# A change to a kernel

A Trainium2 kernel in Tile for eight cores. Each change is traced through the code before it is run; then its result is given, and at the end why.

## The inputs

From the reference program:

~~~python
D_MODEL = 1024
BATCH = 1
SEQ = 512
DEPTH = 2
RET_HEADS = 4
RET_QK_W = D_MODEL // 2
RET_V_W = D_MODEL
RET_QK_DIM = RET_QK_W // RET_HEADS
RET_V_DIM = RET_V_W // RET_HEADS
RET_CHUNK = 128
ROPE_BASE = 10000.0
SB_HEADS = 8
SB_W = D_MODEL // 2
SB_HEAD_DIM = SB_W // SB_HEADS
SB_BLOCK = 128
SSM_W = D_MODEL // 2
SSM_GROUP = 16
SSM_GROUPS = SSM_W // SSM_GROUP
SSM_STATE = 64
DT_MIN = 1e-3
DT_MAX = 1e-1
EPS = 1e-6
IN_SIZES = (RET_QK_W, RET_QK_W, RET_V_W, RET_V_W,
            SB_W, SB_W, SB_W, SB_W,
            SSM_W, SSM_W,
            D_MODEL, D_MODEL, D_MODEL)
IN_W = sum(IN_SIZES)
kernel_name = "hybrid_retention_stickbreak_s5_gated"
F32 = jnp.float32
_drawn_inputs = setup_float32
def setup_float32(seed: int = 0) -> dict:
    key = jax.random.key(0)
    ks = jax.random.split(key, 24)
    L = DEPTH
    def nrm(k, shape, std):
        return jax.random.normal(k, shape, F32) * std
    def gain(k, shape):
        return 1.0 + 0.05 * jax.random.normal(k, shape, F32)
    n_idx = jnp.arange(SSM_STATE, dtype=F32)
    a_re = -0.5 + 0.01 * jax.random.normal(ks[8], (L, SSM_GROUPS, SSM_STATE), F32)
    a_im = math.pi * n_idx + 0.01 * jax.random.normal(ks[9], (L, SSM_GROUPS, SSM_STATE), F32)
    log_dt = jax.random.uniform(ks[10], (L, SSM_GROUPS), F32, math.log(DT_MIN), math.log(DT_MAX))
    return {
        "x": jax.random.normal(ks[0], (BATCH, SEQ, D_MODEL), F32),
        "norm_g": gain(ks[1], (L, D_MODEL)),
        "w_in": nrm(ks[2], (L, D_MODEL, IN_W), D_MODEL ** -0.5),
        "ret_q_norm": gain(ks[3], (L, RET_QK_DIM)),
        "ret_k_norm": gain(ks[4], (L, RET_QK_DIM)),
        "ret_out_norm": gain(ks[5], (L, RET_V_W)),
        "sb_q_norm": gain(ks[6], (L, SB_HEAD_DIM)),
        "sb_k_norm": gain(ks[7], (L, SB_HEAD_DIM)),
        "ssm_a_re": a_re,
        "ssm_a_im": a_im,
        "ssm_log_dt": log_dt,
        "ssm_b_re": nrm(ks[11], (L, SSM_GROUPS, SSM_STATE, SSM_GROUP), (2 * SSM_GROUP) ** -0.5),
        "ssm_b_im": nrm(ks[12], (L, SSM_GROUPS, SSM_STATE, SSM_GROUP), (2 * SSM_GROUP) ** -0.5),
        "ssm_c_re": nrm(ks[13], (L, SSM_GROUPS, SSM_GROUP, SSM_STATE), SSM_STATE ** -0.5),
        "ssm_c_im": nrm(ks[14], (L, SSM_GROUPS, SSM_GROUP, SSM_STATE), SSM_STATE ** -0.5),
        "ssm_d": nrm(ks[15], (L, SSM_W), 1.0),
        "ssm_w_glu": nrm(ks[16], (L, SSM_W, SSM_W), SSM_W ** -0.5),
        "ssm_b_glu": nrm(ks[17], (L, SSM_W), 0.01),
        "proj_a": nrm(ks[18], (L, RET_V_W, D_MODEL), RET_V_W ** -0.5),
        "proj_b": nrm(ks[19], (L, SB_W, D_MODEL), SB_W ** -0.5),
        "proj_c": nrm(ks[20], (L, SSM_W, D_MODEL), SSM_W ** -0.5),
        "w_out": nrm(ks[21], (L, D_MODEL, D_MODEL), D_MODEL ** -0.5),
    }
def setup_float32(seed=0):
    import zlib
    import numpy as np
    out = dict(_drawn_inputs(seed))
    spreads = {}
    factors = {'ret_q_norm': 2.697,
     'sb_q_norm': 8.0,
     'sb_k_norm': 7.893,
     'ssm_a_re': 64.0,
     'ssm_a_im': 34.568,
     'ssm_log_dt': 35.36,
     'ssm_b_re': 49.016,
     'ssm_b_im': 48.352,
     'ssm_c_re': 48.824,
     'ssm_c_im': 49.096,
     'ssm_b_glu': 61.674}
    for name, (base, spread) in spreads.items():
        noise = np.random.default_rng([zlib.crc32(name.encode()), seed]).standard_normal(out[name].shape)
        drawn = base * np.exp(spread * noise) if base else spread * noise
        out[name] = __import__('jax').numpy.asarray(drawn.astype(out[name].dtype))
    for name, factor in factors.items():
        out[name] = (out[name] * factor).astype(out[name].dtype)
    return out
def setup_inputs():
    return {k: jnp.asarray(v).astype(jnp.bfloat16) for k, v in setup_float32(0).items()}
~~~

## The kernel

This version passes the check below. Parts that the changes do not touch are left out, as marked.

~~~python
import math
from contextlib import ExitStack
import ml_dtypes
import numpy as np
import concourse.bass as bass
from concourse import mybir
F32 = mybir.dt.float32
BF = mybir.dt.bfloat16
I32 = mybir.dt.int32
AF = mybir.ActivationFunctionType
OP = mybir.AluOpType
EPS = 1e-6
RG = [list(range(8))]
EIGHT = ("core_a", "core_b", "hbm")
S = 512
MAGIC = 12582912.0
TWO_PI = 6.283185
def input_shard_spec():
    return {
        "ssm_a_re": (None, EIGHT, None),
        "ssm_a_im": (None, EIGHT, None),
        "ssm_log_dt": (None, EIGHT),
        "ssm_b_re": (None, EIGHT, None, None),
        "ssm_b_im": (None, EIGHT, None, None),
        "ssm_c_re": (None, EIGHT, None, None),
        "ssm_c_im": (None, EIGHT, None, None),
        "ssm_d": (None, EIGHT),
        "ret_out_norm": (None, EIGHT),
    }
def _bf(a):
    return np.ascontiguousarray(np.asarray(a, np.float64).astype(np.float32).astype(ml_dtypes.bfloat16))
# ... lines 32 to 41 left out
    kd = np.exp(-lg[:, None] * (np.arange(S)[None, :] + 1)) * 128.0 ** -0.5
    kd = kd.reshape(4, 4, 128).transpose(0, 2, 1)
# ... lines 44 to 72 left out
def kernel(tc, ins, outs):
    nc = tc.nc
    V, A, PE, G = nc.vector, nc.scalar, nc.tensor, nc.gpsimd
    cst = _constants()
    dr = {k: nc.inline_tensor(v, name="cst_" + k) for k, v in cst.items()}
    ORDERED = {mybir.EngineType.SP, mybir.EngineType.PE, mybir.EngineType.Activation, mybir.EngineType.DVE, mybir.EngineType.Pool}
# ... lines 79 to 84 left out
    ):
        def psum(name):
            return pp.tile([128, 512], F32, tag="p", name=name)
        def psumb(name):
            return pp.tile([128, 1024], BF, tag="p", name=name)
        DEP = mybir.DependencyInfo(mybir.DependencyClass.Sync, mybir.DependencyReason.DATA)
        chain = []
        depth = [4]
        def after(ins, on):
            tc.add_manual_dep(ins.ins, on.ins.name, DEP, reason="pacing")
        def ld(out, in_, gate=None, paced=True):
            i = nc.sync.dma_start(out=out, in_=in_)
            if gate is not None:
                after(i, gate)
            if paced and len(chain) >= depth[0]:
                after(i, chain[-depth[0]])
            chain.append(i)
            return i
        xf = wp.tile([128, 4, 1024], BF, tag="w_o", name="xf")
        xin = ins["x"][0].rearrange("(b p) c -> b p c", p=128)
        mats = cp.tile([128, 9, 128], BF, name="mats")
        mview = dr["mats"][:, :].rearrange("p (n c) -> p n c", c=128)
        ident, n1024, n128, n256, blk, pm, tri, mones, ident2 = (mats[:, i, :] for i in range(9))
        vg = cp.tile([16, 128], BF, name="vg")
# ... lines 109 to 115 left out
        iot = cp.tile([128, 208], F32, name="iot")
        nc.sync.dma_start(out=iot[:], in_=dr["iot"][:, :])
        vt = cp.tile([64, 128], BF, name="vt")
        V.memset(vt[:], 0.0)
        ldt = cp.tile([1, 8], BF, name="ldt")
        one_row = cp.tile([1, 128], BF, name="one_row")
# ... lines 122 to 134 left out
        bn = cp.tile([128, 2, 8, 16], BF, name="bn")
        cn = cp.tile([64, 2, 2, 2, 64], BF, name="cn")
        def load_params():
            for ri, nm in enumerate(("re", "im")):
                for d in range(2):
                    ld(bn[64 * d:64 * d + 64, ri], ins["ssm_b_" + nm][:, :, :, :].rearrange("l g p m -> p (l g) m"))
                ld(cn[:, :, ri, 0, :], ins["ssm_c_" + nm][:, :, :, :].rearrange("l g m p -> (g m) l p"))
        diag = iot[:, 144:208]
        cosk = cp.tile([128, 2, 512], BF, name="cosk")
        cosq = cp.tile([128, 2, 512], BF, name="cosq")
        kd = cp.tile([128, 4], F32, name="kd")
        xr = cp.tile([64, 1024], BF, name="xr")
        def load_win(l, parts, gate=None, paced=True):
            w = win[l]
            def sec(t, c0, off, n):
                ld(t[:, :, c0:c0 + n], ins["w_in"][l, :, bass.ds(off, n)].rearrange("(k p) c -> p k c", p=128), gate, paced)
            def til(nm, n):
                w[nm] = wp.tile([128, 8, n], BF, name=f"w_{nm}{l}", tag=f"w_{nm}" + ("" if nm == "g" else str(l)))
                return w[nm]
# ... lines 154 to 178 left out
        def load_late(l, sec, til):
            sec(til("rz", 128), 0, pid * 128 + 2048, 128)
            if l == 0:
                ld(xr[:], ins["x"][0, bass.ds(pid * 64, 64), :])
            sec(til("g", 384), 0, pid * 384 + 6144, 384)
            sec(til("sz", 64), 0, pid * 64 + 4608, 64)
        def load_proj(l, parts=("glu", "b", "c", "a", "o"), w=None, gate=None):
            w = {} if w is None else w
            for nm, src, n in (("glu", "ssm_w_glu", 512), ("b", "proj_b", 1024), ("c", "proj_c", 1024), ("a", "proj_a", 1024), ("o", "w_out", 1024)):
                if nm not in parts:
                    continue
                if nm in "ao":
                    w[nm] = wp.tile([128, 8, 1024], BF, tag="w_" + nm, name="w_" + nm)
# ... lines 192 to 194 left out
                else:
                    w[nm] = wp.tile([128, 4, n], BF, tag="w_" + nm, name="w_" + nm)
# ... lines 197 to 201 left out
        def permute_glu(w):
            w["glup"] = wp.tile([128, 4, 512], BF, tag="w_glup", name="w_glup")
            for k in range(4):
                G.tensor_copy(w["glup"][:, k].rearrange("p (o r q) -> p o r q", o=4, q=16), w["glu"][:, k].rearrange("p (r o q) -> p o r q", o=4, q=16))
# ... lines 206 to 209 left out
        EXPLN = "natural_log_exp_and_others"
        SILU = "silu_and_others"
        A.preload_act_table_set(EXPLN)
        one = iot[:, 78:79]
        eps = cp.tile([128, 1], F32, name="eps")
        V.memset(eps[:], EPS)
        def rsqrt(out, in_):
            n = out.shape[0]
            A.activation(out, in_, AF.Ln, bias=eps[0:n])
            A.activation(out, out, AF.Exp, scale=-0.5)
        def T(shape, name, dt=F32):
            return cp.tile(shape, dt, name=name)
        cols = cp.tile([128, 64], F32, name="cols")
        dt_ = T([128, 8], "dt")
        ar, ai = T([128, 8, 9], "ar"), T([128, 8, 9], "ai")
        rsc = T([128, 2, 4, 64], "rsc")
        rho = T([128, 4], "rho")
        bbr, bbi = T([128, 8, 16], "bbr"), T([128, 8, 16], "bbi")
        cT = T([128, 2, 2, 64], "cT", BF)
        cTn = T([128, 2, 64], "cTn", BF)
        u = T([128, 8, 64], "u", BF)
        KD = T([128, 8, 64], "KD", BF)
        DD = T([128, 64], "DD", BF)
        CO = T([128, 2, 8, 2, 64], "CO", BF)
        H = T([128, 2, 2, 65], "H", BF)
        RH = T([128, 2, 2, 64], "RH")
        def load_cols_a():
            V.tensor_copy(vt[32:48, 64:128], vt[32:48, 0:64])
            pva = psumb("pva")
            PE.transpose(pva[:, 0:16], vt[32:48, :], ident[32:48, 32:48])
            A.activation(cols[:, 32:48], pva[:, 0:16], AF.Copy)
        def load_cols():
            pvt = psumb("pvt")
            PE.transpose(pvt[:, 0:32], vt[0:32, :], ident[0:32, 0:32])
            A.activation(cols[:, 0:32], pvt[:, 0:32], AF.Copy)
            A.activation(cols[:, 20:22], pvt[:, 20:22], AF.Copy, scale=0.375)
        def load_dt():
            pld = psum("pld")
            PE.matmul(pld[:, 0:8], lhsT=one_row[:], rhs=ldt[:], start=True, stop=True)
            A.activation(dt_[:], pld[:, 0:8], AF.Exp)
        gcol = cp.tile([128, 16], F32, name="gcol")
        HT0 = sp.tile([128, 8, 512], BF, tag="HT", name="HT0")
        ss = cp.tile([128, 4], F32, name="ss")
        rr = cp.tile([128, 4], F32, name="rr")
        def stat(b):
            jk = wp.tile([128, 1024], F32, tag=("w_b", "w_a")[b % 2], name="jk")
            if b % 2 == 0:
                A.activation(jk[:], xf[:, b], AF.Square, accum_out=ss[:, b:b + 1])
            else:
                V.scalar_tensor_tensor(jk[:], xf[:, b], 1.0, xf[:, b], OP.mult, OP.mult, accum_out=ss[:, b:b + 1])
        def rnorm(b):
            A.activation(rr[:, b:b + 1], ss[:, b:b + 1], AF.Ln, bias=eps[:], scale=1.0 / 1024)
            A.activation(rr[:, b:b + 1], rr[:, b:b + 1], AF.Exp, scale=-0.5)
        def scale(b):
            hr = wp.tile([128, 1024], BF, tag=("w_c", "w_glu", "w_g", "w_glup")[b], name="hr")
            V.tensor_scalar(hr[:], xf[:, b], rr[:, b:b + 1], None, OP.mult)
            return hr
        def tr(hr):
            pt = psumb("pt")
            for ct in range(8):
                PE.transpose(pt[:, ct * 128:(ct + 1) * 128], hr[:, ct * 128:(ct + 1) * 128], ident)
            return pt[:].rearrange("p (c t) -> p c t", t=128)
        def evac(b, pt3, nv):
            if nv:
                V.tensor_mul(HT0[:, 0:nv, b * 128:(b + 1) * 128], pt3[:, 0:nv], gcol[:, 0:nv].unsqueeze(2).to_broadcast([128, nv, 128]))
            for ct in range(nv, 8):
                A.activation(HT0[:, ct, b * 128:(b + 1) * 128], pt3[:, ct], AF.Copy, scale=gcol[:, ct:ct + 1])
        def warm(n, rhs=xf[:, 0, 0:512]):
            pw = psum("pw")
            for i in range(n):
                PE.matmul(pw[:], lhsT=ident, rhs=rhs, start=i == 0, stop=i == n - 1)
        def norm_gather(xh):
            pss = psum("pss")
            xg, sq = [], []
            for h in range(2):
                q_ = sp.tile([128, 4, 64], BF, tag=f"nsq{h}", name="nsq")
                A.activation(q_[:], xh[h][:], AF.Square)
                for ct in range(4):
                    PE.matmul(pss[:, 0:64], lhsT=n1024, rhs=q_[:, ct, :], start=h == 0 and ct == 0, stop=h == 1 and ct == 3)
                g_ = sp.tile([128, 4, 64], F32, tag=("gs", "rb")[h], name="xg")
                V.tensor_mul(g_[:], xh[h][:], gcol[:, 8 + 4 * h:12 + 4 * h].unsqueeze(2).to_broadcast([128, 4, 64]))
                xg.append(g_)
            r = sp.tile([128, 64], F32, tag="nr", name="nr")
            rsqrt(r[:], pss[:, 0:64])
            HT = sp.tile([128, 8, 8, 64], BF, tag="HT", name="HT")
            with tc.collective(replica_groups=RG, shared_outs=[HT[:, 0:4], HT[:, 4:8]], sems=2) as cc:
                hs = sp.tile([128, 8, 64], BF, tag="hs", name="hs")
                for h in range(2):
                    c4 = slice(4 * h, 4 * h + 4)
                    V.tensor_mul(hs[:, c4], xg[h][:], r[:].unsqueeze(1).to_broadcast([128, 4, 64]))
                    cc.remote_dma_broadcast_einops(HT[:, c4], hs[:, c4], remote_sem=cc.sems[h], repeat="R p c f -> S p c R f")
                for h in range(2):
                    cc.wait_inc(cc.sems[h], 16, acquire=[HT[:, 4 * h:4 * h + 4]])
            return HT[:].rearrange("p c r f -> p c (r f)")
        def param_pre():
# ... lines 305 to 308 left out
            def frac(out, in_, tmp):
                G.tensor_scalar(tmp, in_, MAGIC, MAGIC, OP.add, OP.subtract)
                G.tensor_sub(out, in_, tmp)
            f1, ft = T([128, 8], "f1"), T([128, 8], "ft")
            G.tensor_scalar(th[:], th[:], 1.0 / (2 * math.pi), None, OP.mult)
            frac(f1[:], th[:], ft[:])
            ang = T([128, 8, 19], "ang")
# ... lines 316 to 319 left out
            G.tensor_scalar(ang[:, :, 9:18], ang[:, :, 0:9], 0.25, None, OP.add)
            G.tensor_scalar(ang[:, :, 18:19], f1[:].unsqueeze(2), 0.5, None, OP.mult)
            angt = T([128, 8, 19], "angt")
            frac(ang[:], ang[:], angt[:])
            fs, xs = T([128, 4], "fs"), T([128, 4], "xs")
            for o, src in ((fs, f1), (xs, xx)):
                s4 = src[:].rearrange("p (a d) -> p a d", d=2)
                G.tensor_scalar(o[:], s4[:, :, 0], iot[:, 73:74], None, OP.mult)
                G.tensor_scalar(ft[:, 0:4], s4[:, :, 1], iot[:, 74:75], None, OP.mult)
                G.tensor_add(o[:], o[:], ft[:, 0:4])
            G.tensor_add(mg[:], mg[:], iot[:, 80:88].unsqueeze(2).to_broadcast([128, 8, 9]))
            return xx, xs, fs, ang, mg
        def param_rot(xx, xs, fs, ang, mg):
            rot = sp.tile([128, 2, 4, 64], F32, tag="pa2", name="rot")
            rott = sp.tile([128, 2, 4, 64], F32, tag="pa1", name="rott")
            iotk = iot[:, 9:73].unsqueeze(1).to_broadcast([128, 4, 64])
            V.tensor_mul(rot[:, 0], fs[:].unsqueeze(2).to_broadcast([128, 4, 64]), iotk)
            V.tensor_scalar(rot[:, 1], rot[:, 0], 0.25, None, OP.add)
            V.tensor_scalar(rott[:], rot[:], MAGIC, MAGIC, OP.add, OP.subtract)
            V.tensor_sub(rot[:], rot[:], rott[:])
            return xx, xs, ang, rot, mg
        def param_act(mid, xx, xs, ang, rot, mg):
            A.preload_act_table_set(SILU)
            tau = T([128, 8], "tau")
            A.activation(tau[:], xx[:], AF.Tanh, scale=0.5)
            sc = T([128, 8, 19], "sc")
            A.activation(sc[:], ang[:], AF.Sin, scale=TWO_PI)
            A.activation(rsc[:], rot[:], AF.Sin, scale=TWO_PI)
            mid()
            A.preload_act_table_set(EXPLN)
            A.activation(mg[:], mg[:], AF.Exp)
            A.activation(rho[:], xs[:], AF.Exp, scale=8.0)
            return xx, tau, sc, mg
        def param_inv():
            are, aim = cols[:, 32:40], cols[:, 40:48]
            t1, t2, t3 = T([128, 8], "t1"), T([128, 8], "t2"), T([128, 8], "t3")
            V.tensor_mul(t1[:], are, are)
            V.tensor_mul(t2[:], aim, aim)
            V.tensor_add(t3[:], t1[:], t2[:])
            V.reciprocal(t3[:], t3[:])
            return t1, t2, t3
        def param_post(inv, xx, tau, sc, mg):
            are, aim = cols[:, 32:40], cols[:, 40:48]
            t1, t2, t3 = inv
            em, e2, msk, den = T([128, 8], "em"), T([128, 8], "e2"), T([128, 8], "msk"), T([128, 8], "den")
            V.tensor_scalar(den[:], tau[:], -1.0, 1.0, OP.mult, OP.add)
            V.tensor_mul(msk[:], xx[:], xx[:])
            V.tensor_scalar(den[:], den[:], 0.05, None, OP.max)
# ... lines 368 to 371 left out
            V.tensor_mul(s2[:], sc[:, :, 18], sc[:, :, 18])
            V.scalar_tensor_tensor(em[:], tau[:], 2.0, den[:], OP.mult, OP.mult)
            V.tensor_scalar(e2[:], mg[:, :, 1], 1.0, None, OP.subtract)
            V.tensor_mul(ar[:], mg[:], sc[:, :, 9:18])
# ... lines 376 to 379 left out
            V.tensor_mul(t1[:], ai[:, :, 1], aim)
            V.scalar_tensor_tensor(nre[:], s2[:], -2.0, nr[:], OP.mult, OP.add)
            V.tensor_mul(t2[:], ai[:, :, 1], are)
            cr, ci = T([128, 8], "cr"), T([128, 8], "ci")
# ... lines 384 to 390 left out
        def param_bb(l, cr, ci):
            ls = slice(4 * l, 4 * l + 4)
            u1, u2 = T([128, 4, 16], f"u1{l}"), T([128, 4, 16], f"u2{l}")
            br, bi = bn[:, 0, ls], bn[:, 1, ls]
            crb = cr[:, ls].unsqueeze(2).to_broadcast([128, 4, 16])
            cib = ci[:, ls].unsqueeze(2).to_broadcast([128, 4, 16])
            G.tensor_mul(u1[:], br, crb)
            G.tensor_mul(u2[:], bi, cib)
            G.tensor_sub(bbr[:, ls], u1[:], u2[:])
            G.tensor_mul(u1[:], bi, crb)
            G.tensor_mul(u2[:], br, cib)
            G.tensor_add(bbi[:, ls], u1[:], u2[:])
        def param_c():
            pct = psumb("pct")
            for l in range(2):
                for ri in range(2):
                    PE.transpose(pct[:, (2 * l + ri) * 64:(2 * l + ri + 1) * 64], cn[:, l, ri].rearrange("p d c -> p (d c)"), ident[0:64, 0:64])
            V.tensor_copy(cT[:].rearrange("p a b c -> p (a b c)"), pct[:, 0:256])
            V.tensor_scalar(cTn[:], cT[:, :, 1, :], -1.0, None, OP.mult)
        def cm(l, E, outs, a, b, j0, op):
            ls = slice(4 * l, 4 * l + 4)
            sh = [128, 8, 4, 16]
            t = "ab"[E is G]
            a1 = sp.tile([128, 8, 64], F32, tag="p" + t + "1", name="pa1")
            a2 = sp.tile([128, 8, 64], F32, tag="p" + t + "2", name="pa2")
            for o, (x_, tab) in ((a1, a), (a2, b)):
                E.tensor_mul(o[:].rearrange("p n (g m) -> p n g m", m=16), x_.unsqueeze(1).to_broadcast(sh), tab[:, ls, j0:j0 + 8].rearrange("p g n -> p n g").unsqueeze(3).to_broadcast(sh))
            n = 64 // len(outs)
            for i, o in enumerate(outs):
                E.tensor_tensor(o, a1[:, :, n * i:n * i + n], a2[:, :, n * i:n * i + n], op)
        def param_W(l, ri, E):
            ls = slice(4 * l, 4 * l + 4)
            W = cp.tile([128, 8, 64], BF, name=f"W{ri}{l}", tag=f"W{ri}")
            t0, t1 = (ar, ai) if ri == 0 else (ai, ar)
            cm(l, E, [W[:]], (bbr[:, ls, :], t0), (bbi[:, ls, :], t1), 0, OP.add if ri else OP.subtract)
            return W
        def param_CO(l, ri, E):
            x_, c_i = (t.rearrange("p (g m) -> p g m", m=16) for t in ((cT[:, l, 0], cT[:, l, 1]) if ri == 0 else (cTn[:, l], cT[:, l, 0])))
            t0, t1 = ar, ai
            cm(l, E, [CO[:, ri, :, st, 32 * st:32 * st + 32] for st in range(2)], (x_, t0), (c_i, t1), 1, OP.subtract)
        def param_RH(l):
            for ri in range(2):
                G.tensor_copy(RH[:, ri], rho[:, 2 * l:2 * l + 2].unsqueeze(2).to_broadcast([128, 2, 64]))
            G.memset(RH[:, :, :, 0:1], 0.0)
        def params_mm(l, W):
            GIN = cp.tile([64, 2, 8, 128], BF, name=f"GIN{l}", tag="GIN")
            pg = [psumb("pgin0"), psumb("pgin1")]
            for ri in range(2):
                for n in range(8):
                    PE.transpose(pg[ri][0:64, n * 128:(n + 1) * 128], W[ri][:, n, :], ident)
            pk = psum("pkd")
            for d in range(8):
                PE.matmul(pk[0:64, d * 64:(d + 1) * 64], lhsT=W[0][:, d, :], rhs=cT[:, l, 0, :], start=True, stop=False)
                PE.matmul(pk[0:64, d * 64:(d + 1) * 64], lhsT=W[1][:, d, :], rhs=cTn[:, l, :], start=False, stop=True)
            A.activation(GIN[:, 0].rearrange("p n c -> p (n c)"), pg[0][0:64, :], AF.Copy)
            V.tensor_copy(GIN[:, 1].rearrange("p n c -> p (n c)"), pg[1][0:64, :])
            def kd_():
                V.tensor_mul(KD[0:64], pk[0:64, :].rearrange("p (n c) -> p n c", c=64), diag[0:64].unsqueeze(1).to_broadcast([64, 8, 64]))
                V.tensor_scalar(DD[0:64], ident[0:64, 0:64], cols[0:64, 24 + l:25 + l], None, OP.mult)
            l2 = slice(2 * l, 2 * l + 2)
            return dict(GIN=GIN, kd=kd_, c=rsc[:, 1, l2], s=rsc[:, 0, l2])
        prm = [None, None]
        pvg = psumb("pvg")
        PE.transpose(pvg[:, 0:16], vg[:], ident[0:16, 0:16])
        V.tensor_copy(gcol[:], pvg[:, 0:16])
        stat(0)
        rnorm(0)
        stat(1)
        warm(6)
        hr = [scale(0)]
        rnorm(1)
        load_dt()
        load_cols_a()
# ... lines 464 to 488 left out
        def layer(l, HT, xh):
            w = win[l]
            def proj_steps(nm, c0, n, out):
                def step(ct):
                    return PE.matmul(out, lhsT=w[nm][:, ct, c0:c0 + n], rhs=HT[:, ct, :], start=ct == 0, stop=ct == 7)
                return [lambda ct=ct: step(ct) for ct in range(8)]
            last = []
            def proj(nm, c0, n):
                p = psum("pj_" + nm)
                for f in proj_steps(nm, c0, n, p[0:n, :]):
                    last.append(f())
                return p
            rS = sp.tile([128, 4, 2, 64], BF, tag="rS", name="rS")
            rY = sp.tile([128, 4, 64], BF, tag="rY", name="rY")
            rA = sp.tile([128, 8, 64], BF, tag="rA", name="rA")
            rQ = sp.tile([128, 8, 64], BF, tag="rQ", name="rQ")
            rG = sp.tile([128, 8, 3, 64], BF, tag="rG", name="rG")
            stack = ExitStack()
            cc = stack.enter_context(tc.collective(replica_groups=RG, shared_outs=[rQ[:], rS[:], rY[:], rA[:], rG[:, :, 0:2], rG[:, :, 2:3]], sems=6))
            sA = sp.tile([128, 512], BF, tag="sA", name="sA")
            sQ = sp.tile([128, 512], BF, tag="sQ", name="sQ")
            sY = sp.tile([64, 8, 64], BF, tag="sY", name="sY")
            sS = sp.tile([64, 8, 2, 64], BF, tag="sS", name="sS")
            sG = sp.tile([128, 3, 512], BF, tag="sG", name="sG")
            sq = sp.tile([128, 512], BF, tag="sq", name="sq")
            kn = sp.tile([64, 512], BF, tag="kn", name="kn")
            gq = sp.tile([128, 1], F32, tag="gq", name="gq")
            qn = sp.tile([64, 512], BF, tag="qn", name="qn")
            rk4 = sp.tile([128, 4], F32, tag="rk4", name="rk4")
            sv = sp.tile([128, 4, 64], BF, tag="sv", name="sv")
            pvs = []
            def values(h):
                pv = psum("pv")
                for b in range(2):
                    tb = 2 * h + b
                    for ct in range(8):
                        PE.matmul(pv[:, b * 192:(b + 1) * 192], lhsT=HT[:, ct, tb * 128:(tb + 1) * 128], rhs=w["v"][:, ct, :], start=ct == 0, stop=ct == 7)
                pvs.append(pv)
            def values_sb(h):
                A.activation(sv[:, 2 * h:2 * h + 2, :], pvs[h][:, 0:384].rearrange("p (b c) -> p b c", b=2)[:, :, 128:192], AF.Copy)
            def qk1(nm, gc, p):
                sq = sp.tile([128, 512], BF, tag="rsq" + nm, name="rsq")
                A.activation(sq[:], p[:], AF.Square)
                g = sp.tile([128, 512], BF, tag="rg" + nm, name="rg")
                A.activation(g[:], p[:], AF.Copy, scale=cols[:, gc:gc + 1])
                return sq, g
            def qk2(nm, g, tab):
                pr = psum("prot")
                PE.matmul(pr[:], lhsT=pm, rhs=g[:], start=True, stop=True)
                a = sp.tile([128, 512], BF, tag="ra", name="ra")
                b = sp.tile([128, 512], BF, tag="rb", name="rb")
                c = sp.tile([128, 512], BF, tag="rc" + nm, name="rc")
                def vec():
                    V.tensor_mul(a[:], g[:], tab[:, 0, :])
                    V.tensor_mul(b[:], pr[:], tab[:, 1, :])
                    V.tensor_add(c[:], a[:], b[:])
                return c, vec
            cz = sp.tile([64, 512], F32, tag="cz", name="cz")
            def ssm_in():
                pcu = proj("cuz", 0, 128)
                A.activation(u[0:64], pcu[0:64, :].rearrange("p (c j) -> p j c", j=8), AF.Copy)
                A.activation(cz[:], pcu[64:128, :], AF.Copy)
            spb, ls, els, pzs, wts, sT = [], [], [], [], [], []
            def sb_scores(i):
                n = 512 - 128 * i
                p = psum("pz")
                PE.matmul(p[:, 0:n], lhsT=kn[:, 128 * i:128 * i + 128], rhs=qn[:, 128 * i:512], start=True, stop=True)
                az = sp.tile([128, n], F32, tag=f"az{i}", name="az")
                V.tensor_scalar(az[:], p[:, 0:n], rk4[:, i:i + 1], 30.0, OP.mult, OP.min)
                ls.append(az)
                pzs.append(p)
            def sb_exp(i):
                el = sp.tile([128, 512 - 128 * i], F32, tag=f"el{i}", name="el")
                A.activation(el[:], ls[i][:], AF.Exp)
                A.activation(el[:], el[:], AF.Ln, bias=one)
                els.append(el)
            def sb_soft(i):
                n = 512 - 128 * i
                s_ = sp.tile([128, n], BF, tag=f"sp{i}", name="spl")
                V.scalar_tensor_tensor(s_[:], pzs[i][:, 0:n], rk4[:, i:i + 1], els[i][:], OP.mult, OP.max)
                G.affine_select(s_[:, 0:128], s_[:, 0:128], [[1, 128]], OP.is_gt, 0.0, base=0, channel_multiplier=-1)
                spb.append(s_)
            def sb_sub(i):
                G.tensor_sub(ls[i][:], ls[i][:], els[i][:])
            def sb_after(i, p):
                n = 512 - 128 * i
                PE.matmul(p[:, 0:n], lhsT=tri, rhs=spb[i][:], start=True, stop=i == 3)
                for j in range(i + 1, 4):
                    PE.matmul(p[:, 128 * (j - i):n], lhsT=mones, rhs=spb[j][:], start=False, stop=j == 3)
            def sb_add(i, p):
                V.tensor_add(ls[i][:], ls[i][:], p[:, 0:512 - 128 * i])
            def sb_weight(i):
                wt = sp.tile([128, 512 - 128 * i], BF, tag=f"sp{i}", name="wt")
                A.activation(wt[:], ls[i][:], AF.Exp)
                G.affine_select(wt[:, 0:128], wt[:, 0:128], [[1, 128]], OP.is_gt, 0.0, base=0, channel_multiplier=-1)
                wts.append(wt)
            def ret_scores():
                for jb in range(4):
                    n = 512 - 128 * jb
                    p = psum("psc")
                    PE.matmul(p[:, 0:n], lhsT=kr[:, jb * 128:(jb + 1) * 128], rhs=qr[:, jb * 128:512], start=True, stop=True)
                    s_ = sp.tile([128, n], BF, tag=f"el{jb}", name="sT")
                    A.activation(s_[:], p[:, 0:n], AF.Copy)
                    G.affine_select(s_[:, 0:128], s_[:, 0:128], [[1, 128]], OP.is_ge, 0.0, base=0, channel_multiplier=-1)
                    sT.append(s_)
            qr = sp.tile([128, 512], BF, tag="qr", name="qr")
            v = sp.tile([128, 4, 128], BF, tag="v", name="v")
            def ssm_states():
                pX = [psum("pX0"), psum("pX1")]
                for ri in range(2):
                    for j in range(8):
                        for st in range(2):
                            g2 = slice(32 * st, 32 * st + 32)
                            PE.matmul(pX[st][:, ri * 64:ri * 64 + 64], lhsT=P["GIN"][g2, ri, 7 - j, :], rhs=u[g2, j, :], start=j == 0, stop=j == 7)
                return pX
            def ssm_scan(pX):
                m1 = sp.tile([128, 2, 2, 64], F32, tag="m1", name="m1")
                m2 = sp.tile([128, 2, 2, 64], F32, tag="m2", name="m2")
                Z = sp.tile([128, 2, 2, 64], F32, tag="Z", name="Z")
                gs = sp.tile([128, 2, 2, 64], F32, tag="gs", name="gs")
                for st in range(2):
                    X = pX[st][:, 0:128].rearrange("p (r k) -> p r k", r=2)
                    V.tensor_mul(m1[:, :, st], X, P["c"][:, st].unsqueeze(1).to_broadcast([128, 2, 64]))
                    V.tensor_mul(m2[:, 0, st], X[:, 1], P["s"][:, st])
                    V.tensor_mul(m2[:, 1, st], X[:, 0], P["s"][:, st])
                V.tensor_add(Z[:, 0], m1[:, 0], m2[:, 0])
                V.tensor_sub(Z[:, 1], m1[:, 1], m2[:, 1])
                fl = "p r s k -> p (r s k)"
                V.tensor_tensor_scan(gs[:].rearrange(fl), RH[:].rearrange(fl), Z[:].rearrange(fl), 0.0, OP.mult, OP.add)
                V.tensor_mul(m1[:], gs[:], P["c"].unsqueeze(1).to_broadcast([128, 2, 2, 64]))
                V.tensor_mul(m2[:, 0], gs[:, 1], P["s"])
                V.tensor_mul(m2[:, 1], gs[:, 0], P["s"])
                V.tensor_sub(H[:, 0, :, 1:65], m1[:, 0], m2[:, 0])
                V.tensor_add(H[:, 1, :, 1:65], m1[:, 1], m2[:, 1])
            pqk, prk = psum("pqk"), psum("prk")
            steps_q, steps = proj_steps("sqk", 0, 128, pqk[:]), proj_steps("rk", 0, 128, prk[:])
            first = [f() for f in steps_q[:4]]
# ... lines 626 to 630 left out
            def square_qk():
                A.activation(sq[:], pqk[:], AF.Square)
# ... lines 633 to 639 left out
            A.activation(kn[:], pqk[64:128, :], AF.Copy, scale=cols[64:128, 22 + l:23 + l])
            V.tensor_scalar(gq[0:64], cols[0:64, 22 + l:23 + l], 0.125, None, OP.mult)
            if l == 0:
                pcc = param_post(inv, *pact)
                param_RH(0)
            for f in steps[:4] if l == 0 else steps[4:]:
                f()
            pss = psum("psb")
            pst = psum("pst")
            PE.matmul(pss[0:64, :], lhsT=blk[0:64, 0:64], rhs=sq[0:64, :], start=True, stop=True)
            for i in range(4):
                PE.matmul(pst[:, i:i + 1], lhsT=sq[64:128, i * 128:(i + 1) * 128], rhs=blk[64:128, 64:65], start=True, stop=True)
            if l == 0:
                for f in steps[4:]:
                    f()
            r = sp.tile([64, 512], F32, tag="r", name="r")
            rsqrt(r[:], pss[0:64, :])
            rsqrt(rk4[:], pst[:, 0:4])
            V.scalar_tensor_tensor(qn[:], pqk[0:64, :], gq[0:64], r[:], OP.mult, OP.mult)
            if l == 0:
                param_bb(0, *pcc)
                param_c()
                P = [None, param_W(0, 1, G)]
            sqk, gk = qk1("rk", 18 + l, prk)
            prq = psum("prq")
            steps = proj_steps("rq", 0, 128, prq[:])
            for f in steps:
# ... lines 667 to 669 left out
            for jb in range(4):
                PE.matmul(pst[:, 4 + jb:5 + jb], lhsT=sqk[:, jb * 128:(jb + 1) * 128], rhs=n128[:, 0:1], start=True, stop=True)
            kr, vec_k = qk2("rk", gk, cosk)
            vec_k()
            sqq, gqq = qk1("rq", 16 + l, prq)
            rk = sp.tile([128, 4], F32, tag="rk", name="rk")
            rsqrt(rk[:], pst[:, 4:8])
            qc, vec_q = qk2("rq", gqq, cosq)
            psq = psum("psq")
            PE.matmul(psq[:], lhsT=n128, rhs=sqq[:], start=True, stop=True)
            for i in range(2):
                sb_exp(i)
# ... lines 682 to 687 left out
                sb_sub(i)
            values(1)
            sb_soft(2)
            sb_soft(3)
            if l == 0:
                P[0] = param_W(0, 0, V)
            rq = sp.tile([128, 512], BF, tag="rqn", name="rqn")
            rsqrt(rq[:], psq[:])
            vec_q()
            V.tensor_mul(qr[:], qc[:], rq[:])
            vs = sp.tile([128, 4], F32, tag="vs", name="vs")
            V.tensor_mul(vs[:], rk[:], kd[:])
            for tb in range(4):
                V.tensor_scalar(v[:, tb, :], pvs[tb // 2][:, (tb % 2) * 192:(tb % 2) * 192 + 128], vs[:, tb:tb + 1], None, OP.mult)
            ssm_in()
            values_sb(0)
            values_sb(1)
            if l == 0:
                param_CO(0, 1, G)
                param_CO(0, 0, G)
            pa4 = [psum("paf") for i in range(4)]
            for i in range(4):
                sb_after(i, pa4[i])
            for i in range(2):
                sb_add(i, pa4[i])
            P = params_mm(0, P) if l == 0 else prm[l]
            for i in range(2, 4):
                sb_add(i, pa4[i])
            for i in range(4):
                sb_weight(i)
            ret_scores()
            permute_glu(wpr[l])
            pX = ssm_states()
            ssm_scan(pX)
            if l == 0:
                P["kd"]()
            A.preload_act_table_set(SILU)
            def a2a(i, dst, src, pat):
                cc.remote_dma_broadcast_einops(dst, src, remote_sem=cc.sems[i], rearrange=pat, sizes={"k": 4} if "k" in pat else None)
            kp = "R (k p) S f -> S (R p) k f"
            hp = "R p S f -> S p R f"
            srz = sp.tile([128, 512], F32, tag="srz", name="srz")
            y2 = sp.tile([64, 512], F32, tag="y2", name="y2")
            ssz = sp.tile([64, 512], F32, tag="ssz", name="ssz")
            sqo = sp.tile([128, 512], BF, tag="sq", name="sqo")
            def gate(b, pg=None):
                pg = pg or proj("g", b * 128, 128)
                A.activation(sG[:, b, :], pg[:], AF.Tanh, scale=0.5)
            def ret_out():
                po = psum("po")
                for jb in range(4):
                    PE.matmul(po[:, jb * 128:512], lhsT=v[:, jb, :], rhs=sT[jb][:], start=jb == 0, stop=jb == 3)
                return po
            def ret_square(po):
                A.activation(sqo[:], po[:], AF.Square)
            def ret_send(po):
                V.scalar_tensor_tensor(sA[:], po[:], cols[:, 20 + l:21 + l], srz[:], OP.mult, OP.mult)
                a2a(3, rA[:], sA[:].rearrange("p (s f) -> p s f", f=64), hp)
            def ret_ms():
                pso = psum("pso")
                PE.matmul(pso[:], lhsT=n256, rhs=sqo[:], start=True, stop=True)
                A.activation(sQ[:], pso[:], AF.Copy)
                a2a(0, rQ[:], sQ[:].rearrange("p (s f) -> p s f", f=64), hp)
            def sb_out():
                pyb = psum("pyb")
                for i in range(4):
                    PE.matmul(pyb[0:64, i * 128:512], lhsT=sv[:, i, :], rhs=wts[i][:], start=i == 0, stop=i == 3)
                return pyb
            def sb_send(pyb):
                V.tensor_mul(sY[:].rearrange("p s f -> p (s f)"), pyb[0:64, :], ssz[:])
                a2a(1, rY[:], sY[:], kp)
            def ssm_out():
                py = psum("py")
                psz = psum("psz")
                side = proj_steps("sz", 0, 64, psz[64:128, :])
                side[0]()
                PE.matmul(py[0:64, :], lhsT=DD[:], rhs=u[:].rearrange("p j c -> p (j c)"), start=True, stop=False)
                for d in range(8):
                    if d < 7:
                        side[d + 1]()
                    PE.matmul(py[0:64, d * 64:512], lhsT=KD[:, d, :], rhs=u[:, 0:8 - d, :].rearrange("p j c -> p (j c)"), start=False, stop=False)
                for j in range(8):
                    for ri in range(2):
                        for st in range(2):
                            PE.matmul(py[0:64, j * 64:(j + 1) * 64], lhsT=CO[:, ri, j, st, :], rhs=H[:, ri, st, 0:64], start=False, stop=j == 7 and ri == 1 and st == 1)
                A.activation(y2[:], py[0:64, :], AF.Square)
                A.activation(ssz[:], psz[64:128, :], AF.Silu)
                pys.append(py)
            def ssm_gelu():
                py = pys[0]
                V.tensor_scalar(y2[:], y2[:], 0.044715, 1.0, OP.mult, OP.add)
                V.tensor_mul(y2[:], y2[:], py[0:64, :])
                A.activation(y2[:], y2[:], AF.Tanh, scale=0.7978845608028654)
            pys = []
            def ssm_send():
                py = pys[0]
                V.tensor_scalar(y2[:], y2[:], 1.0, None, OP.add)
                jsc = "p (j s c) -> p j s c"
                V.tensor_mul(sS[:, :, 0, :].rearrange("p s (c j) -> p j s c", j=8), y2[:].rearrange(jsc, j=8, s=8), py[0:64, :].rearrange(jsc, j=8, s=8))
                a2a(2, rS[:].rearrange("p k b f -> p k (b f)"), sS[:].rearrange("p s b f -> p s (b f)"), kp)
            x_ = sp.tile([128, 4, 64], F32, tag="ra", name="rx")
            y_ = sp.tile([128, 4, 64], F32, tag="y1", name="ry")
            t_ = sp.tile([128, 4, 64], F32, tag="rb", name="rt")
            ya = sp.tile([128, 4, 2, 64], BF, tag="ya", name="ya")
            sv2 = rQ[:].rearrange("p (h e) f -> p h e f", e=2)
            ua = rA[:].rearrange("p (h e) f -> p h e f", e=2)
            rn_steps = [
                lambda: V.scalar_tensor_tensor(x_[:], sv2[:, :, 0], EPS, sv2[:, :, 1], OP.add, OP.add),
                lambda: V.tensor_scalar(y_[:].bitcast(I32), x_[:].bitcast(I32), -0.5, 1597463007.0, OP.mult, OP.add),
                lambda: V.tensor_mul(t_[:], y_[:], y_[:]),
                lambda: V.tensor_mul(x_[:], t_[:], x_[:]),
                lambda: V.scalar_tensor_tensor(t_[:], x_[:], -10.0 / 3.0, x_[:], OP.add, OP.mult),
                lambda: V.scalar_tensor_tensor(y_[:], t_[:], 5.0, y_[:], OP.add, OP.mult),
                lambda: V.tensor_mul(ya[:], ua, y_[:].unsqueeze(2).to_broadcast([128, 4, 2, 64])),
            ]
            def rn(n):
                if len(rn_steps) == 7:
                    cc.wait_inc(cc.sems[0], 16, acquire=[rQ[:]])
                    cc.wait_inc(cc.sems[3], 16, acquire=[rA[:]])
                for _ in range(min(n, len(rn_steps))):
                    rn_steps.pop(0)()
            def gate_send(b0, b1, i):
                a2a(i, rG[:, :, b0:b1], sG[:, b0:b1].rearrange("p b (s f) -> p b s f", f=64), "R p b S f -> S p R b f")
# ... lines 811 to 815 left out
            po = ret_out()
            ret_square(po)
            pyb = sb_out()
            ssm_gelu()
            ret_ms()
            gate(1)
            ret_send(po)
            ssm_send()
            sb_send(pyb)
            gate_send(0, 2, 4)
            gate(2)
            gate_send(2, 3, 5)
            rn(7)
            if l == 1:
                xb = sp.tile([128, 8, 64], BF, tag="rgrk", name="xb")
                for h in range(2):
                    G.tensor_copy(xb[:, 4 * h:4 * h + 4], xh[h][:])
            for i, t in ((1, rY[:]), (2, rS[:]), (4, rG[:, :, 0:2]), (5, rG[:, :, 2:3])):
                cc.wait_inc(cc.sems[i], 16, acquire=[t])
            stack.close()
            W = wpr[l]
            gts = rG[:].rearrange("p r b f -> p (r b) f")
            if l == 0:
                param_bb(1, *pcc)
                prm[1] = [param_W(1, 0, G), param_W(1, 1, G)]
            def prj(lhs, rhs, nk, p, c0, c1):
                for ct in range(c0, c1):
                    for k in range(nk):
                        PE.matmul(p[:, (ct - c0) * 64:(ct - c0 + 1) * 64], lhsT=lhs[:, k, ct * 128:(ct + 1) * 128], rhs=rhs[:, k, :], start=k == 0, stop=k == nk - 1)
            def gated(m, b, c0, p):
                n = m.shape[1]
                V.scalar_tensor_tensor(m, gts[:, 8 * b + c0:8 * b + c0 + n], 1.0, p[:, 0:64 * n].rearrange("p (c f) -> p c f", f=64), OP.add, OP.mult)
            def glu():
                pgl = psum("pgl")
                for o in range(4):
                    for k in range(4):
                        i = PE.matmul(pgl[:, o * 64:(o + 1) * 64], lhsT=W["glup"][:, k, o * 128:(o + 1) * 128], rhs=rS[:, k, 0, :], start=k == 0, stop=k == 3)
                        last.append(i)
                ym = sp.tile([128, 4, 64], F32, tag="y1", name="ym")
                gl = sp.tile([128, 4, 64], F32, tag="az2", name="gl")
                bgl = cols[:, 4 * l:4 * l + 4].unsqueeze(2).to_broadcast([128, 4, 64])
                V.scalar_tensor_tensor(gl[:], pgl[:, 0:256].rearrange("p (o f) -> p o f", f=64), 0.5, bgl, OP.mult, OP.add)
                V.scalar_tensor_tensor(ym[:], rS[:, :, 0, :], 0.25, rS[:, :, 1, :], OP.mult, OP.mult)
                A.activation(gl[:], gl[:], AF.Tanh, scale=0.5)
                if l == 0:
                    A.preload_act_table_set(EXPLN)
                yc = sp.tile([128, 4, 64], BF, tag="yc", name="yc")
                V.scalar_tensor_tensor(yc[:], gl[:], 1.0, ym[:], OP.add, OP.mult)
                return yc
            ya8 = ya[:].rearrange("p h e f -> p (h e) f")
            mb = sp.tile([128, 8, 64], F32, tag="srz", name="mb")
            ma = sp.tile([128, 8, 64], F32, tag="y2", name="ma")
            last.clear()
            yc = glu()
            if l == 0:
                depth[0] = 4
                load_win(1, 0, gate=last[0])
                load_win(1, 1)
            for h in range(2):
                pb = psum("pb")
                prj(W["b"], rY[:], 4, pb, 4 * h, 4 * h + 4)
                gated(mb[:, 4 * h:4 * h + 4], 1, 4 * h, pb)
            for h in range(2):
                pa = psum("pa")
                c4 = slice(4 * h, 4 * h + 4)
                prj(W["a"], ya8, 8, pa, 4 * h, 4 * h + 4)
                gated(ma[:, c4], 0, 4 * h, pa)
                V.tensor_add(ma[:, c4], ma[:, c4], mb[:, c4])
            mh = []
            for h in range(2):
                pc = psum("pc")
                prj(W["c"], yc[:], 4, pc, 4 * h, 4 * h + 4)
                mc = sp.tile([128, 4, 64], F32, tag=("gs", "az1")[h], name="mc")
                gated(mc[:], 2, 4 * h, pc)
                m = sp.tile([128, 4, 64], BF, tag=f"mh{h}", name="mh")
                V.tensor_add(m[:], ma[:, 4 * h:4 * h + 4], mc[:])
                mh.append(m)
            if l == 0:
                ptx = psumb("ptx")
                for ct in range(8):
                    PE.transpose(ptx[:, ct * 64:(ct + 1) * 64], xr[:, ct * 128:(ct + 1) * 128], ident[0:64, 0:64])
                for h in range(2):
                    A.activation(xh[h][:].rearrange("p a b -> p (a b)"), ptx[:, 256 * h:256 * h + 256], AF.Copy)
                px = [psum("px0"), psum("px1")]
                def wo(k, ct):
                    PE.matmul(px[ct // 4][:, (ct % 4) * 64:(ct % 4 + 1) * 64], lhsT=W["o"][:, k, ct * 128:(ct + 1) * 128], rhs=mh[k // 4][:, k % 4, :], start=k == 0 and ct % 4 == 0, stop=k == 7 and ct % 4 == 3)
                for ct in range(8):
                    for k in range(4):
                        wo(k, ct)
                x1 = []
                for h in range(2):
# ... lines 907 to 909 left out
                    t = sp.tile([128, 4, 64], F32, tag=f"x1{h}", name="x1")
                    V.scalar_tensor_tensor(t[:], px[h][:, 0:256].rearrange("p (c f) -> p c f", f=64), 0.5, xh[h][:], OP.mult, OP.add)
                    x1.append(t)
                return x1
            pf = [[psum("pf") for c in range(2)] for h in range(2)]
            for k in range(4):
                for h in range(2):
                    PE.matmul(pf[h][k // 2][64 * h:64 * h + 64, (k % 2) * 128:(k % 2 + 1) * 128], lhsT=xb[:, 4 * h + k, :], rhs=ident2, start=k % 2 == 0, stop=False)
            oa = sp.tile([128, 2, 8, 256], BF, tag="HT", name="oa")
            with tc.collective(replica_groups=RG, shared_outs=[oa[:, 0], oa[:, 1]], sems=2) as cc:
                for half, c in ((0, 0), (0, 1), (1, 0), (1, 1)):
                    for k in range(4 * half, 4 * half + 4):
                        for h in range(2):
                            PE.matmul(pf[h][c][64 * h:64 * h + 64, 0:256], lhsT=mh[half][:, k % 4, :], rhs=W["o"][:, k, 512 * h + 256 * c:512 * h + 256 * c + 256], start=False, stop=k == 7)
                    if half == 0:
                        continue
                    ob = sp.tile([128, 256], BF, tag=("sQ", "sA")[c], name="ob")
                    A.activation(ob[0:64, :], pf[0][c][0:64, 0:256], AF.Copy, scale=0.5)
                    V.tensor_scalar(ob[64:128, :], pf[1][c][64:128, 0:256], 0.5, None, OP.mult)
                    cc.remote_dma_broadcast_einops(oa[:, c], ob[:], remote_sem=cc.sems[c], repeat="R p f -> S p R f")
                ov = outs[0][0].rearrange("(r q) (h c f) -> h c q r f", r=8, h=2, c=2)
                for c in range(2):
                    cc.wait_inc(cc.sems[c], 16, acquire=[oa[:, c]])
                    nc.sync.dma_start(out=ov[0, c], in_=oa[0:64, c])
                    nc.scalar.dma_start(out=ov[1, c], in_=oa[64:128, c])
        load_win(0, 1)
        wpr[0] = load_proj(0)
        xh = [sp.tile([128, 4, 64], F32, tag=f"xT{h}", name="xT") for h in range(2)]
        x1 = layer(0, HT0, xh)
        HT1 = norm_gather(x1)
        prm[1] = params_mm(1, prm[1])
        prm[1]["kd"]()
        warm(6, mats[:, 0:4].rearrange("p n c -> p (n c)"))
        param_CO(1, 0, G)
        param_CO(1, 1, G)
        param_RH(1)
        layer(1, HT1, x1)
~~~

## The check

Each version is built for the chip and then run in the instruction-level simulator with its race detector on. The run must end, and the outputs must be finite and agree with the reference within bounds. A version can fail by a data race, a semaphore race, a deadlock, NaN or inf, wrong values, a read of memory that it has not written, or a refusal by the build. The simulator fills memory that was never written with NaN and refuses most reads of bytes that still belong to an earlier tile. Tile gives a tile its slot at its first write; tiles of one tag take their slots in the order in which the code first writes them, while other ready work may be reordered; a deadlock over slots is found when the kernel is built. The race detector takes semaphore waits and drains, with what follows from them, as order. Queue order serves between TensorE's matmuls and transposes, except in the row-tile case below; on another engine it does not order a compute instruction's write after an earlier compute instruction's read, whatever the distance. It also counts as data races, when nothing orders them, two engines on one PSUM bank and 32-partition quadrant, reads included; two matmuls from different row tiles of one tiling mode into one bank and quadrant; and two Pool instructions in which different Q7 cores both read or both write the same 16 partitions, the cores being counted from each operand's start partition. A wait on an engine's compute instruction covers its earlier compute instructions. Most reads of SBUF or PSUM bytes last written under another tensor's name are refused, padding included.

## Change 1, to the kernel above

~~~diff
--- before.py
+++ after.py
@@ -438,17 +438,19 @@
             for ri in range(2):
                 for n in range(8):
                     PE.transpose(pg[ri][0:64, n * 128:(n + 1) * 128], W[ri][:, n, :], ident)
-            pk = psum("pkd")
-            for d in range(8):
-                PE.matmul(pk[0:64, d * 64:(d + 1) * 64], lhsT=W[0][:, d, :], rhs=cT[:, l, 0, :], start=True, stop=False)
-                PE.matmul(pk[0:64, d * 64:(d + 1) * 64], lhsT=W[1][:, d, :], rhs=cTn[:, l, :], start=False, stop=True)
             A.activation(GIN[:, 0].rearrange("p n c -> p (n c)"), pg[0][0:64, :], AF.Copy)
             V.tensor_copy(GIN[:, 1].rearrange("p n c -> p (n c)"), pg[1][0:64, :])
-            def kd_():
+            def kd_mm():
+                pk = psum("pkd")
+                for d in range(8):
+                    PE.matmul(pk[0:64, d * 64:(d + 1) * 64], lhsT=W[0][:, d, :], rhs=cT[:, l, 0, :], start=True, stop=False)
+                    PE.matmul(pk[0:64, d * 64:(d + 1) * 64], lhsT=W[1][:, d, :], rhs=cTn[:, l, :], start=False, stop=True)
+                return pk
+            def kd_(pk):
                 V.tensor_mul(KD[0:64], pk[0:64, :].rearrange("p (n c) -> p n c", c=64), diag[0:64].unsqueeze(1).to_broadcast([64, 8, 64]))
                 V.tensor_scalar(DD[0:64], ident[0:64, 0:64], cols[0:64, 24 + l:25 + l], None, OP.mult)
             l2 = slice(2 * l, 2 * l + 2)
-            return dict(GIN=GIN, kd=kd_, c=rsc[:, 1, l2], s=rsc[:, 0, l2])
+            return dict(GIN=GIN, kd_mm=kd_mm, kd=kd_, c=rsc[:, 1, l2], s=rsc[:, 0, l2])
         prm = [None, None]
         pvg = psumb("pvg")
         PE.transpose(pvg[:, 0:16], vg[:], ident[0:16, 0:16])
@@ -697,8 +699,6 @@
             V.tensor_mul(qr[:], qc[:], rq[:])
             vs = sp.tile([128, 4], F32, tag="vs", name="vs")
             V.tensor_mul(vs[:], rk[:], kd[:])
-            for tb in range(4):
-                V.tensor_scalar(v[:, tb, :], pvs[tb // 2][:, (tb % 2) * 192:(tb % 2) * 192 + 128], vs[:, tb:tb + 1], None, OP.mult)
             ssm_in()
             values_sb(0)
             values_sb(1)
@@ -713,14 +713,18 @@
             P = params_mm(0, P) if l == 0 else prm[l]
             for i in range(2, 4):
                 sb_add(i, pa4[i])
+            for tb in range(4):
+                V.tensor_scalar(v[:, tb, :], pvs[tb // 2][:, (tb % 2) * 192:(tb % 2) * 192 + 128], vs[:, tb:tb + 1], None, OP.mult)
             for i in range(4):
                 sb_weight(i)
+            pX = ssm_states()
+            if l == 0:
+                pkd = P["kd_mm"]()
             ret_scores()
             permute_glu(wpr[l])
-            pX = ssm_states()
             ssm_scan(pX)
             if l == 0:
-                P["kd"]()
+                P["kd"](pkd)
             A.preload_act_table_set(SILU)
             def a2a(i, dst, src, pat):
                 cc.remote_dma_broadcast_einops(dst, src, remote_sem=cc.sems[i], rearrange=pat, sizes={"k": 4} if "k" in pat else None)
@@ -825,7 +829,7 @@
             gate_send(0, 2, 4)
             gate(2)
             gate_send(2, 3, 5)
-            rn(7)
+            rn(6)
             if l == 1:
                 xb = sp.tile([128, 8, 64], BF, tag="rgrk", name="xb")
                 for h in range(2):
@@ -857,6 +861,7 @@
                 V.scalar_tensor_tensor(gl[:], pgl[:, 0:256].rearrange("p (o f) -> p o f", f=64), 0.5, bgl, OP.mult, OP.add)
                 V.scalar_tensor_tensor(ym[:], rS[:, :, 0, :], 0.25, rS[:, :, 1, :], OP.mult, OP.mult)
                 A.activation(gl[:], gl[:], AF.Tanh, scale=0.5)
+                rn(1)
                 if l == 0:
                     A.preload_act_table_set(EXPLN)
                 yc = sp.tile([128, 4, 64], BF, tag="yc", name="yc")
@@ -876,19 +881,20 @@
                 prj(W["b"], rY[:], 4, pb, 4 * h, 4 * h + 4)
                 gated(mb[:, 4 * h:4 * h + 4], 1, 4 * h, pb)
             for h in range(2):
+                pc = psum("pc")
+                c4 = slice(4 * h, 4 * h + 4)
+                prj(W["c"], yc[:], 4, pc, 4 * h, 4 * h + 4)
+                mc = sp.tile([128, 4, 64], F32, tag=("gs", "az1")[h], name="mc")
+                gated(mc[:], 2, 4 * h, pc)
+                V.tensor_add(mb[:, c4], mb[:, c4], mc[:])
+            mh = []
+            for h in range(2):
                 pa = psum("pa")
                 c4 = slice(4 * h, 4 * h + 4)
                 prj(W["a"], ya8, 8, pa, 4 * h, 4 * h + 4)
                 gated(ma[:, c4], 0, 4 * h, pa)
-                V.tensor_add(ma[:, c4], ma[:, c4], mb[:, c4])
-            mh = []
-            for h in range(2):
-                pc = psum("pc")
-                prj(W["c"], yc[:], 4, pc, 4 * h, 4 * h + 4)
-                mc = sp.tile([128, 4, 64], F32, tag=("gs", "az1")[h], name="mc")
-                gated(mc[:], 2, 4 * h, pc)
                 m = sp.tile([128, 4, 64], BF, tag=f"mh{h}", name="mh")
-                V.tensor_add(m[:], ma[:, 4 * h:4 * h + 4], mc[:])
+                V.tensor_add(m[:], ma[:, c4], mb[:, c4])
                 mh.append(m)
             if l == 0:
                 ptx = psumb("ptx")
@@ -938,7 +944,7 @@
         x1 = layer(0, HT0, xh)
         HT1 = norm_gather(x1)
         prm[1] = params_mm(1, prm[1])
-        prm[1]["kd"]()
+        prm[1]["kd"](prm[1]["kd_mm"]())
         warm(6, mats[:, 0:4].rearrange("p n c -> p (n c)"))
         param_CO(1, 0, G)
         param_CO(1, 1, G)
~~~

### Trace

1. The diff, hunk by hunk.
- `params_mm`: the `pkd` PSUM tile (tag "p") and its 16 matmuls move into `kd_mm`; `kd_` takes `pk` as an argument.
- Layer, first part: the four `v[:, tb, :]` multiplies leave their place after `vs`. They read the PSUM tiles `pvs` and the SBUF tile `vs`.
- Layer, second part: these multiplies reappear after `sb_add(2..3)`. `ssm_states()` (pX0, pX1) moves before `ret_scores`, with `kd_mm` between them when l is 0.
- `rn(7)` becomes `rn(6)`; the seventh step writes `ya` and reads `rA` and `y_` (sp tag "y1").
- `glu`: `rn(1)` is inserted after the Tanh, hence after the write of `ym` (sp tag "y1").
- Projections: the c block goes before the a block, `mb` accumulates `mc`, and `m` becomes `ma + mb`.
- Tail: the layer 1 call becomes `prm[1]["kd"](prm[1]["kd_mm"]())`.

2. `kd_mm` operands. Could W be overwritten before the late matmuls? The closure holds the list given to `params_mm`, and rebinding `P` does not alter it. The next tiles of tags "W0" and "W1" come from `prm[1] = [param_W(1, 0, G), param_W(1, 1, G)]`, after `stack.close()`, well after `kd_mm` of layer 0. `cT` and `cTn` are written in `param_c`, before all of this. For layer 1, `kd_mm` runs directly after `params_mm`. Each d opens with start=True and closes with the second matmul before the next d starts. The bank-wide clearing of bits that the Trainium skill states therefore meets no open group, and finished data stays. This closes.

3. PSUM slots, layer 0. Can holding `pvs` longer leave a tile without a slot? At `pgin1` the live tiles can be pv0, pv1, paf0 to paf3, pgin0 and pgin1. That is 8, the number of banks. `pcu` is released by its two ACT copies, which wait on nothing later. The pool's own count is in left-out lines 79 to 84. By code order paf0 and paf1 are already released by `sb_add(0)` and `sb_add(1)` before `params_mm`, which leaves six at that point. The GIN copies release pgin0 and pgin1, then `sb_add(2)` and `sb_add(3)` release paf2 and paf3, and the v multiplies release pv0 and pv1. Next come pX0, pX1, pkd and four psc, seven tiles. The psc tiles are released by ACT copies, pX by `ssm_scan`, and pkd by `kd_` after it. No release of those eight waits on a tag "p" tile after `pgin1`, and none of these seven on one after the seven. Closed for eight slots.

4. Does `v` reach its reader, and is the moved read of `vs` safe? `v` is read by `ret_out`, whose call comes later than the new place. `vs` is written by `V.tensor_mul(vs[:], rk[:], kd[:])` before it, and no other tile of the layer has tag "vs". `tensor_scalar` takes one PSUM tensor input and a [128,1] SBUF scalar, which is legal on VectorE. Closed.

5. `ssm_states` before `ret_scores`. GIN is filled in `params_mm`, and `u` in `ssm_in`, both earlier. The two row tiles st=0 and st=1 write pX0 and pX1, separate banks. `RH`, `rsc` and `H` are used where they were. Closed.

6. `rn(6)` and `rn(1)`. Are the waits still issued? `if len(rn_steps) == 7:` holds at `rn(6)`, so sems 0 and 3 are both awaited there. At `rn(1)` one step remains and no wait repeats. That step is `V.tensor_mul(ya[:], ua, y_[:]...)`; `rA` was acquired. `ya` is written before `prj(W["a"], ya8, ...)`. The values are right if the order can be carried out.

7. The tag of `y_`. `y_ = sp.tile([128, 4, 64], F32, tag="y1", name="ry")` and, in `glu`, `ym = sp.tile([128, 4, 64], F32, tag="y1", name="ym")`. How many slots has "y1"? The pool line is left out, but space bounds it. Per partition the sp tags sum to about: HT 8 KiB; rS, rY, rA, rQ and rG 6.5; sA, sQ, sY, sS and sG 8; sq, kn, qn and sv 3.5; rsq, rg, ra, rb and rc 8; cz 2; az 5; el 5; sp0 to sp3 2.5; qr and v 2; m1, m2, Z and gs 4; r and rqn 3; srz, y2 and ssz 6; y1, ya, yc and mh 3.5; x1 and xT 4; pa1, pa2, pb1 and pb2 8; hs, nsq and nr 2.25. The total is near 81 KiB. Two slots each would take 162 KiB. The printed wp tags w_o 16, w_a 16, w_b 8, w_c 8, w_glu 4, w_glup 4 and w_g 6 add 62, giving 224 against the roughly 208 usable KiB that the Trainium skill gives on the SBUF page. So the pool has one slot per tag, which also fits the hand alternation `("gs", "az1")[h]`.

8. The order on VectorE around "y1". In code order: steps 1 to 6 of rn (step 2 first writes `y_`, step 6 last writes it); then in `glu` the write of `gl`, the write of `ym`, the ACT Tanh, and then rn step 7, reading `y_`. `ym` needs the one slot, and `y_` gives it up only after its last accessor, step 7. Before the change step 7 stood before `ym`, so the slot was free. Now `ym` waits for step 7, which stands behind it on the same engine.

9. Can step 7 go ahead of `ym`? It has no data dependence on `ym`; `rA`, `y_` and the slot of `ya` are all available. If DVE work may be moved, the scheduler issues step 7 first and the wait resolves. The kernel, however, builds `ORDERED = {... PE, Activation, DVE, Pool}`, a set of engines that contains DVE; its use is in left-out lines. By its name it holds these engines to code order. The hand interleaving of the kernel (`rn_steps`, `side` steps, `vec_q` separated from `qk2`) fits such an order. With it, `ym` waits for the release of `y_`, and the release waits for an instruction queued after `ym`: a cycle in layer 0 already, found when the kernel is built.

10. Projections. `mb` (tag "srz") is written by `gated`, then gets `mc` added per half; `ma` is "y2"; `m` reads both. `mc` in "gs" and "az1" follows the last readers of those tags, in `ssm_scan` and `sb_weight`. `yc` is written in `glu`. `ya8` is read only by the a block, now last. The sum is a + b + c in another F32 order. PSUM tiles turn over two at a time. Closed.

11. Weighing. The moved matmuls, v, the scan order and the projections close. One fault remains: `ym` takes the only "y1" slot before the last read of `y_` in `rn(1)`. It is certain if DVE keeps code order, as `ORDERED` indicates, and vanishes if step 7 may be hoisted. The forecast is a slot deadlock at build, with that one doubt.

Verdict before the run: it deadlocks (chance of passing: 22 in 100).

### Result

The version deadlocked.

~~~text
concourse.bass_interp.DeadlockException: Deadlock detected!
Tile ym_987 (needed by I-990, InstTensorScalarPtr from kernel.py::862) is waiting for a slot of tag 'y1' of pool 'work' (bufs=1); all of that tag's slots are held by ry_812.
If the tiles on a line above must be live at the same time, raise bufs= for their tag or give some of them another tag.
Core 0, ins I-992, InstTensorTensor from kernel.py::805 deadlocked waiting for instruction I-990, InstTensorScalarPtr from kernel.py::862 to start in instruction I-992
Core 0, ins I-995, InstTensorScalarPtr from kernel.py::868 deadlocked waiting for instruction I-990, InstTensorScalarPtr from kernel.py::862 to complete in instruction I-995
Core 0, ins I-995, InstTensorScalarPtr from kernel.py::868 deadlocked waiting for instruction I-992, InstTensorTensor from kernel.py::805 to start in instruction I-995
Core 0, ins I-1026, InstTensorScalarPtr from kernel.py::851 deadlocked waiting for instruction I-995, InstTensorScalarPtr from kernel.py::868 to start in instruction I-1026
Core 0, ins I-1044, InstTensorScalarPtr from kernel.py::851 deadlocked waiting for instruction I-1026, InstTensorScalarPtr from kernel.py::851 to start in instruction I-1044
Core 0, ins I-1046, InstMatmult from kernel.py::848 deadlocked waiting for instruction I-995, InstTensorScalarPtr from kernel.py::868 to complete in instruction I-1046
Core 0, ins I-1047, InstMatmult from kernel.py::848 deadlocked waiting for instruction I-995, InstTensorScalarPtr from kernel.py::868 to complete in instruction I-1047
Core 0, ins I-1047, InstMatmult from kernel.py::848 deadlocked waiting for instruction I-1046, InstMatmult from kernel.py::848 to start in instruction I-1047
Core 0, ins I-1048, InstMatmult from kernels/tile_own_
~~~

## Trying a fix

Steps 7 to 9 found this: `ym_987`, written by I-990 (line 862), waits for the single `y1` slot held by `ry_812`, whose last reader is I-992, the `rn(1)` multiply. A repair can give `ym` another free slot; `m1` is idle after `ssm_scan` and equally large.

~~~diff
--- before.py
+++ after.py
@@ -856,5 +856,5 @@
                         i = PE.matmul(pgl[:, o * 64:(o + 1) * 64], lhsT=W["glup"][:, k, o * 128:(o + 1) * 128], rhs=rS[:, k, 0, :], start=k == 0, stop=k == 3)
                         last.append(i)
-                ym = sp.tile([128, 4, 64], F32, tag="y1", name="ym")
+                ym = sp.tile([128, 4, 64], F32, tag="m1", name="ym")
                 gl = sp.tile([128, 4, 64], F32, tag="az2", name="gl")
                 bgl = cols[:, 4 * l:4 * l + 4].unsqueeze(2).to_broadcast([128, 4, 64])
~~~

`ym` now waits only for the `ssm_scan` reads of `m1`, all earlier, so `rn(1)` keeps its new place and `y_` its slot. Both `m1` tiles take 1 KiB per partition, so space is unchanged, and the `yc` write frees `ym` before layer 1 needs `m1`. The remaining risk is a hidden PSUM deadlock from the longer hold of `pvs`, or a left-out use of `m1`; the counts make both unlikely. Chance of passing: 87 in 100.

The patched version passed the check.

The run confirms that the retag cures the slot cycle and shows no PSUM deadlock; it was not run on a chip. Nothing of the change is given up. "`ym` now waits only for the `ssm_scan` reads of `m1`" holds for the slot alone: its write also waits for the count of `rS`. Putting `rn(1)` before the `ym` write would also serve, but lose part of its delay.

## Why change 1 failed

The rule comes from the message: a tile gets the one slot of its tag only after the last read of the tile that holds it. If that read is queued behind the new tile's first write on an engine kept in code order, neither can go. In the earlier kernel `rn(7)` issued the last read of `y_` before `glu`, so `ym` came second and could take the slot.

On a chip. The build stops while the instructions are being ordered, so no program exists and nothing reaches a chip.

The trace in hindsight. The forecast was right. Step 8 decided it, by the order of the instructions on VectorE. The sums of step 7 recount: the sp tags come to 81.25 KiB, and twice that plus 62 gives about 224.

Step 7 inferred one slot from space, because the pool line was left out; the message prints `bufs=1`. Step 9 rested on the name `ORDERED`, whose use was left out; the report that the seventh step waits for the `ym` write "to start" confirms code order on that engine. That closes the doubt of step 11 over hoisting the seventh step. That the cycle is met "in layer 0 already" is likely; the message does not name the layer. The patched version passed with the other moves of the change in place, which agrees with the steps that closed them.

To carry over. When a change moves the last read of a tile later, look for another tile of the same tag first written between the old place and the new one. With one slot, the later read can never free it if that read stands behind the new tile's first write on an engine kept in code order, or waits for that write in any other way, such as through a result made from it.
